# A change to a kernel

A Trainium2 kernel in raw Bass. Each change is traced through the code before it is run; then its result is given, and at the end why.

## The inputs

From the reference program:

~~~python
D_MODEL = 1024
BATCH = 1
SEQ = 128
DEPTH = 2
DEC_BATCH = 1
DEC_SEQ = 512
PAST_LEN = 128
GRID_W = 64
MIX_WIDTH = D_MODEL
CONV_CH = D_MODEL // 4
HYENA_CH = D_MODEL // 4
FOURIER_CH = D_MODEL // 4
HEAD_DIM = 64
N_Q_HEADS = (D_MODEL // 4) // HEAD_DIM
N_KV_HEADS = N_Q_HEADS // 2
Q_PER_KV = N_Q_HEADS // N_KV_HEADS
ATT_CH = N_Q_HEADS * HEAD_DIM
IN_COLS = 2 * CONV_CH + 3 * HYENA_CH + FOURIER_CH + (N_Q_HEADS + 2 * N_KV_HEADS) * HEAD_DIM
CONV_WIDTH = 31
SHORT_WIDTH = 3
HYENA_ORDER = 2
HYENA_EMB = 33
HYENA_FFN = 64
HYENA_DECAY_TARGET = 1e-2
HYENA_FAST_PCT = 0.3
HYENA_SLOW_PCT = 1.5
HYENA_SHIFT = 0.05
WINDOW = 128
ATT_BLOCK = 128
ROPE_BASE = 10000.0
N_GROUPS = 4
EXPERTS_PER_GROUP = 8
N_EXPERTS = N_GROUPS * EXPERTS_PER_GROUP
TOP_K = 2
D_EXPERT = 256
MOE_BLOCK = 256
N_MOD = 6
EPS = 1e-6
NEG_INF = -1e30
kernel_name = "hybrid_prefix_diffusion_trunk_step"
~~~

The reference program's inputs, by name, type and shape:

~~~text
x_prompt: float32 [1, 128, 1024]
x_sample: float32 [1, 512, 1024]
cache_k: float32 [1, 2, 128, 2, 64]
cache_v: float32 [1, 2, 128, 2, 64]
c: float32 [1, 1024]
c_ctx: float32 [1024]
ada_w: float32 [2, 1024, 6144]
ada_b: float32 [2, 6144]
norm1_g: float32 [2, 1024]
norm2_g: float32 [2, 1024]
w_in: float32 [2, 1024, 2048]
conv_dw_w: float32 [2, 31, 256]
conv_dw_b: float32 [2, 256]
conv_ln_g: float32 [2, 256]
conv_ln_b: float32 [2, 256]
hy_short_w: float32 [2, 3, 768]
hy_short_b: float32 [2, 768]
hy_fw1: float32 [2, 33, 64]
hy_fb1: float32 [2, 64]
hy_freq1: float32 [2, 64]
hy_fw2: float32 [2, 64, 64]
hy_fb2: float32 [2, 64]
hy_freq2: float32 [2, 64]
hy_fw3: float32 [2, 64, 1024]
hy_fb3: float32 [2, 1024]
hy_d: float32 [2, 2, 256]
attn_sink: float32 [2, 4]
w_out: float32 [2, 1024, 1024]
router_coarse_w: float32 [2, 1024, 4]
router_coarse_b: float32 [2, 4]
router_fine_w: float32 [2, 1024, 32]
router_fine_b: float32 [2, 32]
exp_gate: float32 [2, 32, 1024, 256]
exp_up: float32 [2, 32, 1024, 256]
exp_down: float32 [2, 32, 256, 1024]
norm_f_g: float32 [1024]
~~~

## The kernel

This version passes the check below. Parts that the changes do not touch are left out, as marked.

~~~python
import numpy as np
import concourse.bass as bass
from concourse import mybir
from contextlib import ExitStack
F32 = mybir.dt.float32
I32 = mybir.dt.int32
U32 = mybir.dt.uint32
ALU = mybir.AluOpType
ACT = mybir.ActivationFunctionType
AX = mybir.AxisListType
P = 128
D = 1024
KC = D // P
LS, LP = 512, 128
T = LS + LP
NT = T // P
DEPTH = 2
CH = 256
TAPS = 31
PAD = TAPS // 2
CONV = LS + PAD + LP
FFN = 64
EMB = 33
HD = 64
NG, EPG, NE, FE = 4, 8, 32, 256
TOPK = 2
SLOTS = 2
GRID_W = 64
EPS = 1e-6
NEG = -1e30
BR = 96
NTHR = -(-T // BR)
NBLK = -(-(T * TOPK + NE * (BR - 1)) // BR // SLOTS) * SLOTS
WSLOT = 6 * D
TWO_PI_HI = 6.28125
TWO_PI_LO = 2.0 * np.pi - TWO_PI_HI
MAGIC = 12582912.0
ROWS = TAPS + 3 + 9 + 3 + 2
R_DWB, R_LNG, R_LNB, R_SW, R_SB, R_HD = TAPS, TAPS + 1, TAPS + 2, TAPS + 3, TAPS + 12, TAPS + 15
def constants():
    c = {}
    f = lambda a: np.ascontiguousarray(a, dtype=np.float32)
    def tile_rows(a):
        return a.reshape(-1, P, a.shape[-1]).transpose(1, 0, 2)
# ... lines 45 to 68 left out
    c["rope"] = f(np.stack([np.tile(np.cos(ang).T, (4, 1)), np.tile(np.sin(ang).T, (4, 1))], axis=1))
# ... lines 70 to 80 left out
    row = lambda n: np.tile(np.arange(n)[None], (P, 1))
    c["iota"] = f(np.concatenate([row(P), val.transpose(0, 2, 1).reshape(P, TOPK * NT)], axis=1))
    return c
def trunk(nc, io, out):
    ctx = ExitStack()
    with ctx:
        def sem(name):
            return ctx.enter_context(nc.semaphore(name))
        words = [0]
        def sb(name, shape, dt=F32):
            return ctx.enter_context(nc.sbuf_tensor(name, shape, dt))
# ... lines 92 to 97 left out
        fwd_p = sb("fwd_p", [P, 1, 2 * LP])
        inv_p = sb("inv_p", [P, 2, LP])
        mix_p = sb("mix_p", [P, 1, 2 * LP])
        mix_c = sb("mix_c", [P, 2, 2 * CH])
        feat = sb("feat", [EMB, T])
        win = sb("win", [P, NT, CH])
        rope = sb("rope", [P, 2, LS])
        sq = sb("sq", [P, 8, P])
        ident, ones, mean_d, mean_c, rot, tri, mask_l, mask_r = [sq[:, i, :] for i in range(8)]
        iota = sb("iota", [P, P + NT * TOPK])
        epsc = sb("epsc", [P, 1])
        c_raw = sb("c_raw", [P, 2, KC])
        c_act = sb("c_act", [P, KC, 2])
        nf = sb("nf", [P, KC])
        ada_b = sb("ada_bs", [P, 6, KC])
        norms = sb("norms", [P, 2, KC])
        prm = sb("prm", [ROWS, CH])
        prmT = sb("prmT", [P, 2, ROWS])
        frow = sb("frow", [4, FFN])
        frowT = sb("frowT", [FFN, 4])
        fw1 = sb("fw1", [EMB, FFN])
        fw2 = sb("fw2", [FFN, FFN])
        fw3_ = sb("fw3", [P, 2 * 2 * CH])
        fw3 = fw3_[0:FFN + 1, :].rearrange("p (a b c) -> p a b c", a=2, b=2)
        brow = sb("brow", [1, 40])
        bcast = sb("bcast", [P, 40])
        wr = sb("wr", [P, KC, 36])
        ckv = sb("ckv", [P, 2, P])
        ckT = sb("ckT", [P, P])
        mods = sb("mods", [P, 6, KC, 2])
        gain = sb("gain", [P, 2, KC, 2])
        WORK = 8192
        work = sb("work", [P, WORK])
        def at(base, off, *dims):
            n = int(np.prod(dims))
            v = base[:, off:off + n]
            if len(dims) == 1:
                return v
            names = "abcd"[:len(dims)]
            return v.rearrange("p (" + " ".join(names) + ") -> p " + " ".join(names),
                               **{x: d for x, d in zip(names[1:], dims[1:])})
# ... lines 139 to 142 left out
        GW = PAD + CONV + PAD
        CW = 3 * LS
# ... lines 145 to 149 left out
        crn = at(work, CW + 2 * GW + 3 * CONV, CONV)
        fX = at(work, WORK - 3840, NT, CH)
        fA = at(work, WORK - 2560, 2, 2, T)
        qraw = at(work, WORK - 2560, 2, T)
        kraw = at(work, WORK - 1280, T)
        vtok = at(work, WORK - 640, NT, P)
        qrope = at(work, 0, 2, LS)
        krope = at(work, 1024, LS)
        prob = at(work, 1536, 4, 512)
        probT = at(work, 3584, 4, 512)
        otok = at(work, 5632, 256)
        ast = sb("ast", [P, 2, 8, 4])
        kvo = sb("kvo", [P, 2, P])
        u = ([yT[:, 2 + c, :] for c in range(2)] + [at(ring[:, 0, :], 4 * D + i * T, T) for i in range(3)]
             + [fw3_[:, 0:T]])
        zs = at(work, 3840, NT, CH)
        ctmp = at(work, 5120, 2, 2, 2, CH)
        h1 = at(work, 2 * T, T)
        h2 = at(work, 3 * T, T)
        fa_ = at(work, 4 * T, T)
        fk_ = at(work, 5 * T, T)
        ftime = at(work, 6 * T, 2, 2, CH)
        fabs = at(work, 6 * T + 1024, 2, 2, CH)
        fsum = at(work, 6 * T + 2048, 2, 2, CH)
        adarow = at(work, 2 * T, 2 * D)
        kspec = at(hflat, 0, 2, NT, CH)
        yspec = at(hflat, 2560, 2, NT, CH)
# ... lines 177 to 187 left out
        R = [0]
        def rt(*dims):
            o = R[0]
            R[0] += int(np.prod(dims))
            return at(yflat, o, *dims)
# ... lines 193 to 202 left out
        top = [rt(NT) for _ in range(2)]
        tidx = rt(NT)
        both = rt(NT + 1, NE)
        before = rt(NT + 1, NE)
# ... lines 207 to 230 left out
        tabs = sb("tabs", [P, 2, NBLK + SLOTS], I32)
        icol = sb("icol", [P, SLOTS, 2], I32)
        ps = ctx.enter_context(nc.psum_tensor("ps", [P, 8, 512], F32))
        H_dram = nc.dram_tensor("h_scratch", (T, D), F32, kind="Internal").ap()
        K_dram = nc.dram_tensor("k_scratch", (2, P, 2 * NT * CH), F32, kind="Internal").ap()
        Y_dram = nc.dram_tensor("y_scratch", (T * TOPK, D), F32, kind="Internal").ap()
# ... lines 237 to 239 left out
        set_up = sem("set_up")
# ... lines 241 to 256 left out
        row_ev = sem("row_ev")
        ada_t = sem("ada_t")
        par_mm = sem("par_mm")
        par_ev = sem("par_ev")
        mods_ok = sem("mods_ok")
# ... lines 262 to 295 left out
        kv_out = sem("kv_out")
# ... lines 297 to 410 left out
        I_CONV, I_FOUR, I_ATT, I_HY, I_OUT = 8, 9, 10, 11, 12
        ITEMS = 14
        def wait_item(eng, i):
            eng.wait_ge(w_full[i % SLOTS], 16 * (i // SLOTS))
        def slot(i, *dims):
            return at(ring[:, i % SLOTS, :], 0, *dims)
        GRP = ((0, LS), (LS, T))
        def tap(m, j):
            r = R_SW + 3 * j + m // 2
            return prmT[:, m % 2, r:r + 1]
        def last_of_layer(eng, name):
            eng.drain().then_inc(arrived, 1)
            eng.wait_ge(go[name], 1)
            eng.sem_clear(go[name])
        block = ctx.enter_context(nc.Block())
        @block.sync
        def _(sp):
# ... lines 428 to 431 left out
            def ada_first(l, i):
                sp.dma_start(slot(i, WSLOT), io["ada_w"][l].rearrange("(p k) n -> p k n", k=KC)[:, i, :]).then_inc(ada_in[i], 16)
            def table(dst, name):
                full = dst[:, :] if len(dst.shape) == 2 else dst[:, :, :]
                sp.dma_start(full, io["c_" + name]).then_inc(const_in, 16)
# ... lines 437 to 444 left out
            with sp.Fori(0, DEPTH) as l:
# ... lines 446 to 476 left out
                with sp.Fori(0, turns) as j:
                    for s in range(SLOTS):
# ... lines 479 to 481 left out
                        for q, name in ((0, "exp_gate"), (1, "exp_up")):
                            src = io[name].rearrange("l e (p k) f -> (l e) p (k f)", k=KC)
                            sp.dma_start(gw[:, q, :], src[l * NE + e]).then_inc(wg_full[s], 16)
                        if s == 0:
                            sp.wait_ge(xg_in[1], 16)
                        src = io["exp_down"].rearrange("l e (p k) f -> (l e) p (k f)", k=2)
                        sp.dma_start(gw[:, 2, :], src[l * NE + e]).then_inc(wd_full[s], 16)
                for s in range(SLOTS):
                    sp.wait_ge(y_out[s], turns * 16 + 16)
# ... lines 491 to 496 left out
                for i in range(SLOTS):
                    ada_first(DEPTH - 1, i)
                sp.wait_ge(kv_out, 32)
                sp.wait_ge(arrived, 4)
                sp.sem_clear(layer_range)
# ... lines 502 to 504 left out
            for t in range(NT):
                sp.wait_ge(hs_ev, 2 * t + 2)
                dst = out["y_sample"][0, t * P:(t + 1) * P, :] if t < 4 else out["y_prompt"][0]
                sp.dma_start(dst, work[:, t * D:(t + 1) * D]).then_inc(out_st, 16)
            for i in range(SLOTS):
                sp.wait_ge(ada_in[i], 16 * (DEPTH + 1))
            sp.wait_ge(out_st, 16 * NT)
        @block.gpsimd
        def _(pool):
            pool.dma_start(c_raw[:, 0, :], io["c"][0].rearrange("(p k) -> p k", k=KC)).then_inc(cond_in, 16)
            pool.dma_start(c_raw[:, 1, :], io["c_ctx"].rearrange("(p k) -> p k", k=KC)).then_inc(cond_in, 16)
            pool.dma_start(nf[:, :], io["norm_f_g"].rearrange("(p k) -> p k", k=KC)).then_inc(cond_in, 16)
            pool.memset(epsc[:, :], EPS).then_inc(set_up, 1)
            def parameters(l):
                for dst, src in (
                        (frow[0:1, :], io["hy_fb1"][l].rearrange("(a c) -> a c", a=1)),
                        (frow[1:2, :], io["hy_freq1"][l].rearrange("(a c) -> a c", a=1)),
                        (frow[2:3, :], io["hy_fb2"][l].rearrange("(a c) -> a c", a=1)),
                        (frow[3:4, :], io["hy_freq2"][l].rearrange("(a c) -> a c", a=1)),
                        (fw1[:, :], io["hy_fw1"][l]),
                        (fw2[:, :], io["hy_fw2"][l]),
                        (fw3_[0:FFN, :], io["hy_fw3"][l]),
                        (fw3_[FFN:FFN + 1, :],
                         io["hy_fb3"][l].rearrange("(a c) -> a c", a=1))):
                    pool.dma_start(dst, src).then_inc(fpar_in, 16)
                for dst, src in (
                        (ada_b[:, :, :], io["ada_b"][l].rearrange("(a p k) -> p a k", a=6, k=KC)),
                        (norms[:, 0, :], io["norm1_g"][l].rearrange("(p k) -> p k", k=KC)),
                        (norms[:, 1, :], io["norm2_g"][l].rearrange("(p k) -> p k", k=KC)),
                        (prm[0:TAPS, :], io["conv_dw_w"][l]),
                        (prm[R_DWB:R_DWB + 1, :], io["conv_dw_b"][l].rearrange("(a c) -> a c", a=1)),
                        (prm[R_LNG:R_LNG + 1, :], io["conv_ln_g"][l].rearrange("(a c) -> a c", a=1)),
                        (prm[R_LNB:R_LNB + 1, :], io["conv_ln_b"][l].rearrange("(a c) -> a c", a=1)),
                        (prm[R_SW:R_SW + 9, :], io["hy_short_w"][l].rearrange("j (g c) -> (j g) c", c=CH)),
                        (prm[R_SB:R_SB + 3, :], io["hy_short_b"][l].rearrange("(g c) -> g c", c=CH)),
                        (prm[R_HD:R_HD + 2, :], io["hy_d"][l]),
                        (brow[:, 0:4], io["attn_sink"][l].rearrange("(a c) -> a c", a=1)),
                        (brow[:, 4:8], io["router_coarse_b"][l].rearrange("(a c) -> a c", a=1)),
                        (brow[:, 8:40], io["router_fine_b"][l].rearrange("(a c) -> a c", a=1)),
                        (ckv[:, 0, :], io["cache_k"][0, l].rearrange("t h d -> t (h d)")),
                        (ckv[:, 1, :], io["cache_v"][0, l].rearrange("t h d -> t (h d)"))):
                    pool.dma_start(dst, src).then_inc(par_in, 16)
            def router_weights(l):
                for n0, n1, name in ((0, NG, "router_coarse_w"), (NG, NG + NE, "router_fine_w")):
                    pool.dma_start(wr[:, :, n0:n1], io[name][l].rearrange("(p k) n -> p k n", k=KC)).then_inc(par_in, 16)
            def modulate_context(n, xn_sem, hc_sem):
                for k in range(KC):
                    pool.wait_ge(xn_sem, k + 1)
                    nc.gpsimd.tensor_scalar(hT[:, k, LS:T], hT[:, k, LS:T], gain[:, n, k, 1:2], mods[:, 3 * n, k, 1:2],
                                            ALU.mult, ALU.add).then_inc(hc_sem, 1)
            parameters(0)
            router_weights(0)
            with pool.Fori(0, DEPTH) as l:
                for o in range(2):
                    for t in range(NT):
                        pool.wait_ge(hy_abs, NT * o + t + 1)
                        g = 0 if t < 4 else 1
                        if t == 0 and o:
                            pool.wait_ge(hy_norm, 1)
                        if t in (0, 4):
                            last = pool.tensor_copy(fsum[:, g, :, :], fabs[:, t % 2, :, :])
                        else:
                            last = pool.tensor_tensor(fsum[:, g, :, :], fsum[:, g, :, :], fabs[:, t % 2, :, :], ALU.add)
                        last.then_inc(hy_sum, 1)
                        pool.wait_ge(hy_sum, 7 * o + t + 1)
                    for g in range(2):
                        pool.tensor_tensor(fsum[:, g, 0, :], fsum[:, g, 0, :], fsum[:, g, 1, :], ALU.add).then_inc(hy_sum, 1)
                pool.wait_ge(mods_ok, 2)
                modulate_context(0, xn0, hc0)
                pool.wait_ge(at_ev, 8)
                for q, name in ((0, "state_k"), (1, "state_v")):
                    pool.dma_start(out[name][0, l].rearrange("t h d -> t (h d)"), kvo[:, q, :]).then_inc(kv_out, 16)
                modulate_context(1, xn1, hc1)
                for s in range(SLOTS):
                    pool.dma_start(xg[:, s, :], io["x_prompt"][0]).then_inc(y_out[s], 16)
                parameters(DEPTH - 1)
                pool.wait_ge(ro_mm, 1)
                router_weights(DEPTH - 1)
                for s in range(SLOTS):
                    pool.wait_ge(y_out[s], 16)
                for q in range(2):
                    pool.wait_ge(hs_st[q], 16 * ((NT + 1 - q) // 2))
                pool.wait_ge(ro_tok, 1)
                turns = pool.value_load(nturn[0:1, 0:1], min_val=1, max_val=NBLK // 2)
                def gather_rows(s):
                    pool.indirect_dma_start(
                        xg[0:BR, s, :], None, H_dram[:, :],
                        bass.IndirectOffsetOnAxis(ap=icol[0:BR, s, 0:1].bitcast(U32), axis=0),
                        bounds_check=T - 1, oob_is_err=False).then_inc(xg_in[s], 16)
# ... lines 594 to 607 left out
                        pool.sem_inc(pool_nop)
                        pool.wait_ge(xt_mm[s], j + 1)
                        pool.sem_inc(pool_nop)
                        gather_rows(s)
                        pool.wait_ge(ye_a[s], j + 2)
                        pool.sem_inc(pool_nop)
                        pool.wait_ge(ye_d[s], j + 2)
                        pool.sem_inc(pool_nop)
                        pool.indirect_dma_start(
                            Y_dram[:, :], bass.IndirectOffsetOnAxis(ap=icol[0:BR, s, 1:2].bitcast(U32), axis=0),
                            ye[0:BR, s, :], None,
                            bounds_check=T * TOPK - 1, oob_is_err=False).then_inc(y_out[s], 16)
                pool.wait_ge(kv_out, 32)
                for s in range(SLOTS):
                    pool.wait_ge(xg_in[s], turns * 16 + 16)
                    pool.sem_inc(pool_nop)
                    pool.wait_ge(y_out[s], turns * 16 + 16)
                    pool.sem_inc(pool_nop)
                pool.dma_reset(layer_range)
                last_of_layer(pool, "pool")
            pool.wait_ge(par_in, 16 * 17 * (DEPTH + 1))
            pool.wait_ge(fpar_in, 16 * 8 * (DEPTH + 1))
        @block.tensor
        def _(pe):
            mm = nc.tensor.matmul
            def group(k, n, lhsT_of, tile_s, tile_p, rhs=hT):
                mm(tile_s, lhsT_of(k), rhs[:, k, 0:LS], start=(k == 0), stop=(k == n - 1))
                return mm(tile_p, lhsT_of(k), rhs[:, k, LS:T], start=(k == 0), stop=(k == n - 1))
            def mean_square(ss_sem, ms_sem):
                pe.wait_ge(ss_sem, KC - 1)
                mm(ps[:, 0, :], mean_d, hT[:, 0, 0:LS], start=True, stop=True)
                mm(ps[:, 1, 0:LP], mean_d, hT[:, 0, LS:T], start=True, stop=True).then_inc(ms_sem, 1)
            pe.wait_ge(x_in, 48)
            for t in range(NT):
                if t >= 2:
                    pe.wait_ge(xT_in, 2 * (t - 1))
                for k in range(KC):
                    last = nc.tensor.transpose(ps[:, 4 * (t % 2) + k // 4, (k % 4) * P:(k % 4 + 1) * P],
                                               work[:, t * D + k:(t + 1) * D:KC], ident)
                last.then_inc(xT_mm, 1)
            pe.wait_ge(xT_in, 2 * NT)
            pe.wait_ge(c_ready, 1)
            with pe.Fori(0, DEPTH) as l:
                def ada(k):
                    if k < SLOTS:
                        pe.wait_ge(ada_in[k], l * 16 + 16)
                    else:
                        wait_item(pe, k)
                    w = slot(k, 6 * D)
                    for b in range(4):
                        for g in range(3):
                            col = 2 * D * g + 512 * b
                            last = mm(ps[32 * g:32 * g + 2, 4 + b, :], c_act[:, k, :], w[:, col:col + 512],
                                      start=(k == 0), stop=(k == KC - 1))
                    last.then_inc(w_used, 1)
                def filter_rows(o):
                    for t in range(NT):
                        n = NT * o + t
                        if t >= 2:
                            pe.wait_ge(hy_raw, n - 1)
                        mm(ps[:, t % 2, :], h2[0:FFN + 1, t * P:(t + 1) * P], fw3[:, :, o, :],
                           start=True, stop=True).then_inc(hy_f, 1)
                def filter_spectrum(o):
                    pe.wait_ge(hy_eo, NT * (o + 1))
                    for q in range(2):
# ... lines 673 to 694 left out
                pe.wait_ge(const_in, 16 * 9)
                nc.tensor.transpose(ps[0:FFN, 2, 0:4], frow[:, :], ident[0:4, 0:4]).then_inc(row_mm, 1)
                mm(ps[0:FFN, 0, :], fw1[:, :], feat[:, 0:LS], start=True, stop=True)
                mm(ps[0:FFN, 1, 0:LP], fw1[:, :], feat[:, LS:T], start=True, stop=True).then_inc(hy_m1, 1)
# ... lines 699 to 709 left out
                pe.wait_ge(hy_rn, 1)
                filter_rows(1)
                ada(6)
                pe.wait_ge(par_in, l * (16 * 17) + 16 * 17)
                filter_spectrum(1)
                pe.wait_ge(hy_ke, 8)
                for c in range(2):
                    nc.tensor.transpose(ps[:, 3, c * ROWS:(c + 1) * ROWS], prm[:, c * P:(c + 1) * P], ident[0:ROWS, 0:ROWS])
                mm(ps[:, 3, 104:144], ones[0:1, :], brow[:, :], start=True, stop=True)
                nc.tensor.transpose(ps[:, 3, 144:272], ckv[:, 0, :], ident).then_inc(par_mm, 1)
                ada(7)
                pe.wait_ge(hy_rn, 2)
                for g in range(3):
                    pe.wait_ge(row_ev, g + 1)
                    for a in range(2):
                        for q in range(KC):
                            o = (a * KC + q) * 2
                            last = nc.tensor.transpose(ps[:, g, o:o + 2],
                                                       adarow[32 * g:32 * g + 2, a * D + q:(a + 1) * D:KC],
                                                       ident[32 * g:32 * g + 2, 32 * g:32 * g + 2])
                    last.then_inc(ada_t, 1)
                wait_item(pe, I_CONV)
                pe.wait_ge(par_ev, 3)
                pe.wait_ge(mods_ok, 4)
                w = slot(I_CONV, KC, 512)
                for c in range(2):
                    for m in (2 + c, c):
                        for k in range(KC):
                            if c == 0 and m == 2:
                                pe.wait_ge(h_s[0], k + 1)
                                pe.wait_ge(hc0, k + 1)
                            last = group(k, KC, lambda k: w[:, k, m * P:(m + 1) * P], ps[:, m, :], ps[:, 4 + m, 0:LP])
                        last.then_inc(cv_mm, 1)
                wait_item(pe, I_FOUR)
                w = slot(I_FOUR, KC, CH)
                pe.wait_ge(cv_glu, 2)
# ... lines 746 to 789 left out
                for m in range(3):
                    pe.wait_ge(at_ev, 4 if m < 2 else 6)
                    src = qraw[:, m, 0:LS] if m < 2 else kraw[:, 0:LS]
                    mm(ps[:, m, :], rot, src, start=True, stop=True).then_inc(at_rot, 1)
                pe.wait_ge(cv_tap, 2 * TAPS)
                for c in range(2):
# ... lines 796 to 800 left out
                def hyena_tile(m, k0, k1):
                    if m and k0 == 0:
                        pe.wait_ge(hy_uc, m + 1)
                    for k in range(k0, k1):
                        last = mm(ps[:, 7, :], w_hy[:, k, m * P:(m + 1) * P], hT[:, k, 0:LS],
                                  start=(k == 0), stop=(k == KC - 1))
                    if k1 == KC:
                        last.then_inc(hy_u, 1)
# ... lines 809 to 822 left out
                def score(i, h):
                    if i > 0:
                        pe.wait_ge(at_exp, 4 * (i - 1) + h + 1)
                    p0, m = HD * (h // 2), h % 2
                    if i < 4:
                        lo, hi = max(i - 1, 0), min(i + 2, 4)
                        mm(ps[:, h, 0:P], qraw[p0:p0 + HD, m, i * P:(i + 1) * P], ckT[p0:p0 + HD, :], start=True, stop=True)
                        last = mm(ps[:, h, P:P + (hi - lo) * P], qrope[p0:p0 + HD, m, i * P:(i + 1) * P],
                                  krope[p0:p0 + HD, lo * P:hi * P], start=True, stop=True)
                    else:
                        last = mm(ps[:, h, 0:P], qraw[p0:p0 + HD, m, LS:T], kraw[p0:p0 + HD, LS:T], start=True, stop=True)
                    last.then_inc(at_s, 1)
# ... lines 835 to 923 left out
                def rows_of_h(t):
                    if t >= 2:
                        pe.wait_ge(hs_ev, 2 * (t - 1))
                    for k in range(KC):
                        last = nc.tensor.transpose(ps[:, 4 + 2 * (t % 2) + k // 4, (k % 4) * P:(k % 4 + 1) * P],
                                                   hT[:, k, t * P:(t + 1) * P], ident)
                    last.then_inc(hs_mm, 1)
# ... lines 931 to 947 left out
                def rows_in(s):
                    for k in range(KC):
                        last = nc.tensor.transpose(ps[:, k // 4, (k % 4) * P:(k % 4 + 1) * P],
                                                   xg[:, s, k * P:(k + 1) * P], ident)
                    return last
# ... lines 953 to 997 left out
            for t in range(NT):
                if t >= 2:
                    pe.wait_ge(hs_ev, 2 * (t - 1))
                for k in range(KC):
                    if t == 0:
                        pe.wait_ge(h0, k + 1)
                    last = nc.tensor.transpose(ps[:, 2 + 2 * (t % 2) + k // 4, (k % 4) * P:(k % 4 + 1) * P],
                                               hT[:, k, t * P:(t + 1) * P], ident)
                last.then_inc(hs_mm, 1)
        @block.scalar
        def _(act):
            A = nc.scalar.activation
            def squares(ready, step_, base, sq_sem):
                for k in range(KC):
                    act.wait_ge(ready, base + step_ * k)
                    A(hT[:, k, :], xT[:, k, :], ACT.Square).then_inc(sq_sem, 1)
            def root(ms_sem, rt_sem):
                act.wait_ge(ms_sem, 1)
                A(rms[:, 0:LS], ps[:, 0, :], ACT.Sqrt, bias=epsc[:, :]).then_inc(rt_sem, 1)
                A(rms[:, LS:T], ps[:, 1, 0:LP], ACT.Sqrt, bias=epsc[:, :]).then_inc(rt_sem, 1)
            def modulate(n, xn_sem, h_sem):
                for k in range(KC):
                    act.wait_ge(xn_sem, k + 1)
                    A(hT[:, k, 0:LS], hT[:, k, 0:LS], ACT.Identity, scale=gain[:, n, k, 0:1],
                      bias=mods[:, 3 * n, k, 0:1]).then_inc(h_sem, 1)
            for t in range(NT):
                act.wait_ge(xT_mm, t + 1)
                for q in range(2):
                    A(xT[:, 4 * q:4 * q + 4, t * P:(t + 1) * P],
                      ps[:, 4 * (t % 2) + q, :].rearrange("p (k t) -> p k t", k=4), ACT.Copy).then_inc(xT_in, 1)
            act.wait_ge(cond_in, 16 * 3)
            for g in range(2):
                last = A(c_act[:, :, g], c_raw[:, g, :], ACT.Silu)
            last.then_inc(c_ready, 1)
            act.wait_ge(set_up, 1)
            act.wait_ge(xT_in, 2 * NT)
            with act.Fori(0, DEPTH):
                squares(xT_in, 0, 2 * NT, sq0)
                root(ms0, rt0)
                act.wait_ge(hy_a1, 1)
                A(h1[0:FFN, :], fa_[0:FFN, :], ACT.Sin).then_inc(hy_s1, 1)
                act.wait_ge(hy_a2, 1)
                A(h2[0:FFN, :], fa_[0:FFN, :], ACT.Sin).then_inc(hy_s2, 1)
                for o in range(2):
                    for t in range(NT):
                        n = NT * o + t
                        act.wait_ge(hy_eo, n + 1)
# ... lines 1045 to 1047 left out
                    if o:
                        act.wait_ge(k_out, 16)
                    for q in range(2):
                        act.wait_ge(hy_k, 3 * o + q + 1)
                        A(knew[:, q, 0:4, :], ps[:, 2 * q:2 * q + 2, :].rearrange("p b (f c) -> p (b f) c", f=2), ACT.Copy) \
                            .then_inc(hy_ke, 1)
                    act.wait_ge(hy_k, 3 * o + 3)
                    for q in range(2):
                        A(knew[:, q, 4, :], ps[:, 0, q * CH:(q + 1) * CH], ACT.Copy).then_inc(hy_ke, 1)
                    act.wait_ge(hy_ke, 4 * (o + 1))
                    act.dma_start(K_dram[o], knew.rearrange("p q t c -> p (q t c)")).then_inc(k_out, 16)
                act.wait_ge(w_used, KC)
                A(adarow[0:2, :], ps[0:2, 4:8, :].rearrange("p b c -> p (b c)"), ACT.Copy).then_inc(row_ev, 1)
                act.wait_ge(mods_ok, 2)
                modulate(0, xn_s[0], h_s[0])
                for c in range(2):
                    act.wait_ge(cv_mm, 2 * c + 1)
                    for (a, b), bank in ((GRP[0], 2 + c), (GRP[1], 6 + c)):
                        last = A(sig[:, c, a:b], ps[:, bank, 0:b - a], ACT.Sigmoid)
                    last.then_inc(cv_sig, 1)
                for t in range(NT):
                    act.wait_ge(fo_x, t + 1)
                    A(fX[:, t, :], ps[:, t, 0:CH], ACT.Copy).then_inc(fo_xe, 1)
                for c in range(2):
                    for q in range(2):
                        act.wait_ge(fo_a, 2 * c + q + 1)
                        A(fA[:, c, q, 0:LS], ps[:, (5 + 2 * c + q) % 8, :], ACT.Copy).then_inc(fo_ae, 1)
                for c in range(2):
                    act.wait_ge(fo_a, 5 + c)
                    A(fA[:, c, :, LS:T], ps[:, 1 + c, 0:CH].rearrange("p (q t) -> p q t", q=2), ACT.Copy) \
                        .then_inc(fo_ae, 1)
                act.wait_ge(k_out, 32)
                for m in range(2):
                    act.wait_ge(fo_b, m + 1)
                    A(yT[:, 4 + m, 0:LS], ps[:, 3 + m, :], ACT.Copy).then_inc(yc_ok, 1)
                    A(yT[:, 4 + m, LS:T], ps[:, 5 + m, 0:LP], ACT.Copy).then_inc(yc_ok, 1)
                for m in range(2):
                    act.wait_ge(at_mm, m + 1)
# ... lines 1086 to 1089 left out
                act.wait_ge(at_mm, 3)
                A(kraw[:, 0:LS], ps[:, 4, :], ACT.Copy).then_inc(at_ev, 1)
                A(kraw[:, LS:T], ps[:, 5, 0:LP], ACT.Copy).then_inc(at_ev, 1)
                act.wait_ge(at_mm, 4)
                A(vtok[:, 0:4, :], ps[:, 6, :].rearrange("p (t c) -> p t c", t=4), ACT.Copy).then_inc(at_ev, 1)
                act.wait_ge(at_mm, 5)
                A(vtok[:, 4, :], ps[:, 7, P:2 * P], ACT.Copy)
                A(kvo[:, :, :], ps[:, 7, 0:256].rearrange("p (q c) -> p q c", q=2), ACT.Copy).then_inc(at_ev, 1)
                act.wait_ge(ln_ctr, 2)
                for c in range(2):
# ... lines 1100 to 1105 left out
                act.wait_ge(ln_var, 1)
                A(crs[:, 0:LS], ps[:, 5, :], ACT.Sqrt, bias=epsc[:, :]).then_inc(ln_rt, 1)
                A(crs[:, LS:CONV], ps[:, 4, 0:CONV - LS], ACT.Sqrt, bias=epsc[:, :]).then_inc(ln_rt, 1)
                for c in range(2):
                    act.wait_ge(ln_out, c + 1)
                    for (a, b), o in ((GRP[0], 0), (GRP[1], PAD)):
                        A(yT[:, c, a:b], acc[:, c, a + o:b + o], ACT.Silu, scale=prmT[:, c, R_LNG:R_LNG + 1],
                          bias=prmT[:, c, R_LNB:R_LNB + 1]).then_inc(ya_ok, 1)
                def exponentials(i):
                    nk = (3, 4, 4, 3, 1)[i]
                    act.wait_ge(at_max, i + 1)
                    A(ast[:, i % 2, 3, :], ast[:, i % 2, 2, :], ACT.Exp)
                    for h in range(4):
                        if i > 0:
                            act.wait_ge(at_t, 4 * (i - 1) + h + 1)
                        A(prob[:, h, 0:nk * P], ps[:, h, 0:nk * P], ACT.Exp, bias=ast[:, i % 2, 1, h:h + 1], scale=HD ** -0.5,
                          accum_out=ast[:, i % 2, 4, h:h + 1]).then_inc(at_exp, 1)
                def middle_tap(m):
                    act.wait_ge(hy_u, m + 2)
                    A(u[m][:, 0:LS], ps[:, 7, :], ACT.Identity, scale=tap(m, 1), bias=tap(m, 3)).then_inc(hy_u1, 1)
                middle_tap(0)
                act.wait_ge(ya_ok, 4)
                exponentials(0)
                for i in range(NT):
                    nk = (3, 4, 4, 3, 1)[i]
                    for h in range(4):
                        act.wait_ge(at_t, 4 * i + h + 1)
                        if i > 0 and h == 0:
                            act.wait_ge(at_pv, i)
                        A(probT[:, h, 0:nk * P], ps[:, 4 + h % 2, 0:nk * P], ACT.Copy).then_inc(at_te, 1)
                    if i + 1 < NT:
                        exponentials(i + 1)
# ... lines 1138 to 1141 left out
                for o in range(2):
                    for c in range(2):
                        act.wait_ge(hy_zt, 2 * o + c + 1)
                        A(zs[:, 0:4, c * P:(c + 1) * P], ps[:, c, :].rearrange("p (t c) -> p t c", t=4), ACT.Copy)
                        A(zs[:, 4, c * P:(c + 1) * P], ps[:, 2 + c, 0:P], ACT.Copy).then_inc(hy_z, 1)
                squares(x_mid, 2, 2, sq1)
                root(ms1, rt1)
# ... lines 1149 to 1151 left out
                for t in range(NT):
# ... lines 1153 to 1155 left out
                    for q in range(2):
                        A(htok[:, t % 2, 512 * q:512 * q + 512], ps[:, 4 + 2 * (t % 2) + q, :], ACT.Copy).then_inc(hs_ev, 1)
                act.wait_ge(ro_sub2, 1)
                A(emx[:, :], ediff[:, :], ACT.Exp).then_inc(ro_exp2, 1)
# ... lines 1160 to 1165 left out
                def rows_out(s):
                    for q in range(2):
                        A(xe[:, s, 4 * q:4 * q + 4, :], ps[:, q, :].rearrange("p (k t) -> p k t", k=4)[:, :, 0:BR], ACT.Copy) \
                            .then_inc(xe_ok[s], 1)
                act.wait_ge(xt_mm[0], 1)
                rows_out(0)
                with act.Fori(0, turns) as j:
                    for s in range(SLOTS):
                        act.wait_ge(g_mm[s], j + 1)
                        A(sg[:, s, :], ps[:, 2, 0:2 * BR], ACT.Silu).then_inc(sg_ok[s], 1)
                        act.wait_ge(xt_mm[1 - s], j + 1 if s == 0 else j + 2)
                        rows_out(1 - s)
                        act.wait_ge(y_mm[s], j * 2 + 2)
                        act.wait_ge(y_out[s], j * 16 + 16)
                        A(ye[0:BR, s, 0:512], ps[0:BR, 6, :], ACT.Copy).then_inc(ye_a[s], 1)
                for s in range(SLOTS):
                    act.wait_ge(y_out[s], turns * 16 + 16)
                for t in range(NT):
                    act.wait_ge(yc_in[t % 2], 16 * (t // 2 + 1))
                    if t >= 2:
                        act.wait_ge(yc_mm, t - 1)
                    A(ysum[:, t % 2, :], ycomb[:, t % 2, 0, :], ACT.Copy, scale=wgt[0][:, t:t + 1]).then_inc(yc_first, 1)
                last_of_layer(act, "act")
            squares(xT_in, 0, 2 * NT, sq0)
            root(ms0, rt0)
            for k in range(KC):
                act.wait_ge(xn0, k + 1)
                A(hT[:, k, :], hT[:, k, :], ACT.Copy, scale=nf[:, k:k + 1]).then_inc(h0, 1)
            for t in range(NT):
                act.wait_ge(hs_mm, t + 1)
                for q in range(2):
                    A(work[:, t * D:(t + 1) * D].rearrange("p (c k) -> p k c", k=KC)[:, 4 * q:4 * q + 4, :],
                      ps[:, 2 + 2 * (t % 2) + q, :].rearrange("p (k c) -> p k c", k=4), ACT.Copy).then_inc(hs_ev, 1)
        @block.vector
        def _(dve):
            V = nc.vector
            chain = [0]
            def step(ins):
                chain[0] += 1
                ins.then_inc(dchain, 1)
                dve.wait_ge(dchain, chain[0])
            def bc(ap, n):
                return ap.rearrange("p (a b) -> p a b", b=1).to_broadcast([P, ap.shape[1], n])
            def row(ap, n):
                return ap.rearrange("p (b a) -> p b a", b=1).to_broadcast([P, n, ap.shape[1]])
            def add_square(k, sq_sem, ss_sem):
                dve.wait_ge(sq_sem, k + 1)
                if k >= 2:
                    dve.wait_ge(ss_sem, k - 1)
                V.tensor_tensor(hT[:, 0, :], hT[:, 0, :], hT[:, k, :], ALU.add).then_inc(ss_sem, 1)
            def normalise(rt_sem, xn_sem):
                dve.wait_ge(rt_sem, 2)
                step(V.reciprocal(rinv[:, :], rms[:, :]))
                for k in range(KC):
                    V.tensor_tensor(hT[:, k, :], xT[:, k, :], rinv[:, :], ALU.mult).then_inc(xn_sem, 1)
            def residual(t):
                dve.wait_ge(yc_mm, t + 1)
                for k in range(KC):
                    x = xT[:, k, t * P:(t + 1) * P]
                    g = 0 if t < 4 else 1
                    V.scalar_tensor_tensor(out=x, in0=ps[:, 2 * (t % 2) + k // 4, (k % 4) * P:(k % 4 + 1) * P],
                                           scalar=mods[:, 5, k, g:g + 1], in1=x, op0=ALU.mult, op1=ALU.add) \
                        .then_inc(x_new, 1)
            with dve.Fori(0, DEPTH):
# ... lines 1230 to 1233 left out
                def sine_argument(done):
                    a, k = fa_[0:FFN, :], fk_[0:FFN, :]
                    step(V.tensor_scalar(k, a, 1 / (2 * np.pi), MAGIC, ALU.mult, ALU.add))
                    step(V.tensor_scalar(k, k, -MAGIC, None, ALU.add))
                    step(V.scalar_tensor_tensor(out=a, in0=k, scalar=-TWO_PI_HI, in1=a, op0=ALU.mult, op1=ALU.add))
                    step(V.scalar_tensor_tensor(out=a, in0=k, scalar=-float(TWO_PI_LO), in1=a, op0=ALU.mult, op1=ALU.add))
                    V.tensor_scalar(a, a, 3.1415925, -3.1415925, ALU.min, ALU.max).then_inc(done, 1)
# ... lines 1241 to 1250 left out
                for o in range(2):
                    for t in range(NT):
# ... lines 1253 to 1263 left out
                        if t in (0, 4):
                            step(V.tensor_tensor(evod[:, t, 0, :], f[:, 0, :], f[:, 1, :], ALU.add))
                            step(V.tensor_copy(f[0:1, 0, :], evod[0:1, t, 0, :]))
                            V.memset(f[0:1, 1, :], 0.0).then_inc(hy_eo, 1)
                        else:
                            V.tensor_tensor(evod[:, t, 0, :], f[:, 0, :], f[:, 1, :], ALU.add).then_inc(hy_eo, 1)
                    dve.wait_ge(hy_norm, o + 1)
                    step(V.tensor_scalar(rnorm[:, o, :], ps[:, 1, 0:4], EPS, None, ALU.add))
                    V.reciprocal(rnorm[:, o, :], rnorm[:, o, :]).then_inc(hy_rn, 1)
                dve.wait_ge(par_mm, 1)
                V.tensor_copy(prmT[:, :, :], ps[:, 3, 0:2 * ROWS].rearrange("p (c r) -> p c r", c=2)).then_inc(par_ev, 1)
                V.tensor_copy(bcast[:, :], ps[:, 3, 104:144]).then_inc(par_ev, 1)
                V.tensor_copy(ckT[:, :], ps[:, 3, 144:272]).then_inc(par_ev, 1)
                def shift_scale_gate(g):
                    dve.wait_ge(ada_t, g + 1)
                    V.tensor_tensor(mods[:, 2 * g:2 * g + 2, :, :].rearrange("p a k g -> p (a k) g"),
                                    ps[:, g, 0:32].rearrange("p (a g) -> p a g", g=2),
                                    bc(ada_b[:, 2 * g:2 * g + 2, :].rearrange("p a k -> p (a k)"), 2), ALU.add).then_inc(mods_ok, 1)
                def norm_gain(n, ready):
                    dve.wait_ge(mods_ok, ready)
                    V.scalar_tensor_tensor(out=gain[:, n, :, :], in0=mods[:, 3 * n + 1, :, :], scalar=1.0,
                                           in1=bc(norms[:, n, :], 2), op0=ALU.add, op1=ALU.mult).then_inc(mods_ok, 1)
                dve.wait_ge(row_ev, 1)
                V.tensor_copy(adarow[32:34, :], ps[32:34, 4:8, :].rearrange("p b c -> p (b c)")).then_inc(row_ev, 1)
                shift_scale_gate(0)
                norm_gain(0, 1)
                V.tensor_copy(adarow[64:66, :], ps[64:66, 4:8, :].rearrange("p b c -> p (b c)")).then_inc(row_ev, 1)
                shift_scale_gate(1)
                shift_scale_gate(2)
                norm_gain(1, 4)
                dve.wait_ge(xn0, KC)
                for c in range(2):
                    V.memset(glu[:, c, 0:PAD], 0.0)
                    V.memset(glu[:, c, PAD + LS:2 * PAD + LS], 0.0)
                    last = V.memset(glu[:, c, GW - PAD:GW], 0.0)
                step(last)
                for c in range(2):
                    dve.wait_ge(cv_sig, c + 1)
                    dve.wait_ge(cv_mm, 2 * c + 2)
                    V.tensor_tensor(glu[:, c, PAD:PAD + LS], ps[:, c, :], sig[:, c, 0:LS], ALU.mult)
                    V.tensor_tensor(glu[:, c, 2 * PAD + LS:2 * PAD + T], ps[:, 4 + c, 0:LP], sig[:, c, LS:T],
                                    ALU.mult).then_inc(cv_glu, 1)
                dve.wait_ge(cv_glu, 2)
                for j in range(TAPS):
                    for c in range(2):
                        if j == 0:
                            V.tensor_scalar(acc[:, c, :], glu[:, c, j:j + CONV], prmT[:, c, j:j + 1],
                                            prmT[:, c, R_DWB:R_DWB + 1], ALU.mult, ALU.add).then_inc(cv_tap, 1)
                        else:
                            dve.wait_ge(cv_tap, 2 * j + c - 1)
                            V.scalar_tensor_tensor(out=acc[:, c, :], in0=glu[:, c, j:j + CONV], scalar=prmT[:, c, j:j + 1],
                                                   in1=acc[:, c, :], op0=ALU.mult, op1=ALU.add).then_inc(cv_tap, 1)
                for m in range(3):
                    src, dst = (qraw[:, m, 0:LS], qrope[:, m, :]) if m < 2 else (kraw[:, 0:LS], krope[:, :])
                    dve.wait_ge(at_rot, m + 1)
                    V.tensor_tensor(ps[:, m, :], ps[:, m, :], rope[:, 1, :], ALU.mult)
                    step(V.tensor_tensor(dst, src, rope[:, 0, :], ALU.mult))
                    V.tensor_tensor(dst, dst, ps[:, m, :], ALU.add).then_inc(at_rope, 1)
                def outer_tap(m, which, src, dst):
                    n = src.shape[-1]
                    a, b = (1, 0) if which == 0 else (0, 1)
                    return V.scalar_tensor_tensor(out=dst[:, a:n - b], in0=src[:, b:n - a], scalar=tap(m, which),
                                                  in1=dst[:, a:n - b], op0=ALU.mult, op1=ALU.add)
                def outer_taps(m):
                    dve.wait_ge(hy_u1, m + 2)
                    step(outer_tap(m, 0, ps[:, 7, :], u[m][:, 0:LS]))
                    outer_tap(m, 2, ps[:, 7, :], u[m][:, 0:LS]).then_inc(hy_uc, 1)
# ... lines 1331 to 1347 left out
                def divide(i):
                    dve.wait_ge(at_exp, 4 * i + 4)
                    step(V.tensor_tensor(ast[:, i % 2, 6, :], ast[:, i % 2, 3, :], ast[:, i % 2, 4, :], ALU.add))
                    step(V.reciprocal(ast[:, i % 2, 7, :], ast[:, i % 2, 6, :]))
                    dve.wait_ge(at_pv, i + 1)
                    V.tensor_tensor(otok.rearrange("p (h c) -> p h c", h=4), ps[:, 6, 0:256].rearrange("p (h c) -> p h c", h=4),
                                    bc(ast[:, i % 2, 7, :], HD), ALU.mult).then_inc(at_o, 1)
                def maximum(i):
                    nk = (3, 4, 4, 3, 1)[i]
# ... lines 1357 to 1418 left out
                step(V.tensor_reduce(gmax[:, :], lc, AX.X, ALU.max))
                V.tensor_tensor(gt[:, :, :], lc, bc(gmax[:, :], NG), ALU.subtract).then_inc(ro_sub, 1)
                step(V.tensor_tensor(goh[:, :, :], lc, bc(gmax[:, :], NG), ALU.is_lt))
                step(V.scalar_tensor_tensor(out=goh[:, :, :], in0=goh[:, :, :], scalar=1000.0, in1=row(iota[:, 0:NG], NT),
# ... lines 1423 to 1475 left out
                step(V.tensor_tensor(ohs[:, :, :], row(iota[:, 0:BR], 2 * NT), bc(sr, BR), ALU.is_equal))
                V.tensor_tensor(ohb[:, :, :], ohb[:, :, :], bc(iota[:, P:P + 2 * NT], NBLK + SLOTS), ALU.mult).then_inc(ro_1h, 1)
                dve.wait_ge(ro_tm, 1)
                step(V.tensor_scalar(tabz[0:BR, :], ps[0:BR, 2, 0:NBLK + SLOTS], 0.0, 8192.0, ALU.is_equal, ALU.mult))
# ... lines 1480 to 1513 left out
INPUTS = ("x_prompt x_sample cache_k cache_v c c_ctx ada_w ada_b norm1_g norm2_g w_in conv_dw_w conv_dw_b "
# ... lines 1515 to 1517 left out
OUTPUTS = {"y_prompt": (1, LP, D), "y_sample": (1, LS, D), "state_k": (1, DEPTH, LP, 2, HD),
           "state_v": (1, DEPTH, LP, 2, HD)}
def program(nc, arrays):
    io = {}
    for name, a in arrays.items():
        io[name] = nc.dram_tensor("in_" + name, a.shape, mybir.dt.from_np(a.dtype), kind="ExternalInput").ap()
    out = {n: nc.dram_tensor("out_" + n, s, F32, kind="ExternalOutput").ap() for n, s in OUTPUTS.items()}
    trunk(nc, io, out)
def kernel(**inputs):
    import concourse.bacc as bacc
    from concourse.bass_utils import run_bass_kernel_spmd
    arrays = {n: np.ascontiguousarray(inputs[n]) for n in INPUTS}
    arrays.update({"c_" + n: a for n, a in constants().items()})
    nc = bacc.Bacc("TRN2", target_bir_lowering=False, num_devices=1)
    program(nc, arrays)
    r = run_bass_kernel_spmd(nc, [{"in_" + n: a for n, a in arrays.items()}], core_ids=[0])
    return tuple(r.results[0]["out_" + n] for n in OUTPUTS)
~~~

## The check

Each version is built for the chip and then run in the instruction-level simulator with its race detector on. The run must end, and the outputs must be finite and agree with the reference within bounds. A version can fail by a data race, a semaphore race, a deadlock, NaN or inf, wrong values, a read of memory that it has not written, or a refusal by the build. The simulator fills memory that was never written with NaN and refuses most reads of bytes that still belong to an earlier tile.

## Change 1, to the kernel above

~~~diff
--- before.py
+++ after.py
@@ -107,11 +107,13 @@
         iota = sb("iota", [P, P + NT * TOPK])
         epsc = sb("epsc", [P, 1])
         c_raw = sb("c_raw", [P, 2, KC])
-        c_act = sb("c_act", [P, KC, 2])
+        c_act = sb("c_act", [P, KC, 32])
         nf = sb("nf", [P, KC])
         ada_b = sb("ada_bs", [P, 6, KC])
         norms = sb("norms", [P, 2, KC])
-        prm = sb("prm", [ROWS, CH])
+        prm_ = sb("prm", [P, CH])
+        prm = prm_[0:ROWS, :]
+        kvo = prm_.rearrange("p (q c) -> p q c", q=2)
         prmT = sb("prmT", [P, 2, ROWS])
         frow = sb("frow", [4, FFN])
         frowT = sb("frowT", [FFN, 4])
@@ -159,7 +161,6 @@
         probT = at(work, 3584, 4, 512)
         otok = at(work, 5632, 256)
         ast = sb("ast", [P, 2, 8, 4])
-        kvo = sb("kvo", [P, 2, P])
         u = ([yT[:, 2 + c, :] for c in range(2)] + [at(ring[:, 0, :], 4 * D + i * T, T) for i in range(3)]
              + [fw3_[:, 0:T]])
         zs = at(work, 3840, NT, CH)
@@ -514,6 +515,7 @@
             pool.dma_start(c_raw[:, 0, :], io["c"][0].rearrange("(p k) -> p k", k=KC)).then_inc(cond_in, 16)
             pool.dma_start(c_raw[:, 1, :], io["c_ctx"].rearrange("(p k) -> p k", k=KC)).then_inc(cond_in, 16)
             pool.dma_start(nf[:, :], io["norm_f_g"].rearrange("(p k) -> p k", k=KC)).then_inc(cond_in, 16)
+            pool.memset(c_act[:, :, :], 0.0)
             pool.memset(epsc[:, :], EPS).then_inc(set_up, 1)
             def parameters(l):
                 for dst, src in (
@@ -569,7 +571,7 @@
                         pool.wait_ge(hy_sum, 7 * o + t + 1)
                     for g in range(2):
                         pool.tensor_tensor(fsum[:, g, 0, :], fsum[:, g, 0, :], fsum[:, g, 1, :], ALU.add).then_inc(hy_sum, 1)
-                pool.wait_ge(mods_ok, 2)
+                pool.wait_ge(mods_ok, 3)
                 modulate_context(0, xn0, hc0)
                 pool.wait_ge(at_ev, 8)
                 for q, name in ((0, "state_k"), (1, "state_v")):
@@ -577,6 +579,7 @@
                 modulate_context(1, xn1, hc1)
                 for s in range(SLOTS):
                     pool.dma_start(xg[:, s, :], io["x_prompt"][0]).then_inc(y_out[s], 16)
+                pool.wait_ge(kv_out, 32)
                 parameters(DEPTH - 1)
                 pool.wait_ge(ro_mm, 1)
                 router_weights(DEPTH - 1)
@@ -617,7 +620,6 @@
                             Y_dram[:, :], bass.IndirectOffsetOnAxis(ap=icol[0:BR, s, 1:2].bitcast(U32), axis=0),
                             ye[0:BR, s, :], None,
                             bounds_check=T * TOPK - 1, oob_is_err=False).then_inc(y_out[s], 16)
-                pool.wait_ge(kv_out, 32)
                 for s in range(SLOTS):
                     pool.wait_ge(xg_in[s], turns * 16 + 16)
                     pool.sem_inc(pool_nop)
@@ -654,10 +656,10 @@
                     else:
                         wait_item(pe, k)
                     w = slot(k, 6 * D)
-                    for b in range(4):
-                        for g in range(3):
-                            col = 2 * D * g + 512 * b
-                            last = mm(ps[32 * g:32 * g + 2, 4 + b, :], c_act[:, k, :], w[:, col:col + 512],
+                    for b in range(3):
+                        for g in range(4):
+                            col = D * g + 512 * b if b < 2 else 4 * D + 512 * g
+                            last = mm(ps[32 * g:32 * g + 32, 4 + b, :], c_act[:, k, :], w[:, col:col + 512],
                                       start=(k == 0), stop=(k == KC - 1))
                     last.then_inc(w_used, 1)
                 def filter_rows(o):
@@ -719,18 +721,18 @@
                 nc.tensor.transpose(ps[:, 3, 144:272], ckv[:, 0, :], ident).then_inc(par_mm, 1)
                 ada(7)
                 pe.wait_ge(hy_rn, 2)
-                for g in range(3):
-                    pe.wait_ge(row_ev, g + 1)
-                    for a in range(2):
-                        for q in range(KC):
-                            o = (a * KC + q) * 2
-                            last = nc.tensor.transpose(ps[:, g, o:o + 2],
-                                                       adarow[32 * g:32 * g + 2, a * D + q:(a + 1) * D:KC],
-                                                       ident[32 * g:32 * g + 2, 32 * g:32 * g + 2])
-                    last.then_inc(ada_t, 1)
+                pe.wait_ge(row_ev, 1)
+                for q in range(KC):
+                    last = nc.tensor.transpose(ps[:, q // 4, (q % 4) * P:(q % 4 + 1) * P], adarow[:, q:D:KC], ident)
+                last.then_inc(ada_t, 1)
+                pe.wait_ge(row_ev, 3)
+                pe.wait_ge(par_ev, 3)
+                for q in range(KC):
+                    last = nc.tensor.transpose(ps[:, 2 + q // 4, (q % 4) * P:(q % 4 + 1) * P], adarow[:, D + q:2 * D:KC], ident)
+                last.then_inc(ada_t, 1)
                 wait_item(pe, I_CONV)
                 pe.wait_ge(par_ev, 3)
-                pe.wait_ge(mods_ok, 4)
+                pe.wait_ge(mods_ok, 9)
                 w = slot(I_CONV, KC, 512)
                 for c in range(2):
                     for m in (2 + c, c):
@@ -1026,10 +1028,10 @@
                     A(xT[:, 4 * q:4 * q + 4, t * P:(t + 1) * P],
                       ps[:, 4 * (t % 2) + q, :].rearrange("p (k t) -> p k t", k=4), ACT.Copy).then_inc(xT_in, 1)
             act.wait_ge(cond_in, 16 * 3)
+            act.wait_ge(set_up, 1)
             for g in range(2):
                 last = A(c_act[:, :, g], c_raw[:, g, :], ACT.Silu)
             last.then_inc(c_ready, 1)
-            act.wait_ge(set_up, 1)
             act.wait_ge(xT_in, 2 * NT)
             with act.Fori(0, DEPTH):
                 squares(xT_in, 0, 2 * NT, sq0)
@@ -1057,8 +1059,8 @@
                     act.wait_ge(hy_ke, 4 * (o + 1))
                     act.dma_start(K_dram[o], knew.rearrange("p q t c -> p (q t c)")).then_inc(k_out, 16)
                 act.wait_ge(w_used, KC)
-                A(adarow[0:2, :], ps[0:2, 4:8, :].rearrange("p b c -> p (b c)"), ACT.Copy).then_inc(row_ev, 1)
-                act.wait_ge(mods_ok, 2)
+                A(adarow[:, 0:D], ps[:, 4:6, :].rearrange("p b c -> p (b c)"), ACT.Copy).then_inc(row_ev, 1)
+                act.wait_ge(mods_ok, 3)
                 modulate(0, xn_s[0], h_s[0])
                 for c in range(2):
                     act.wait_ge(cv_mm, 2 * c + 1)
@@ -1274,23 +1276,28 @@
                 V.tensor_copy(prmT[:, :, :], ps[:, 3, 0:2 * ROWS].rearrange("p (c r) -> p c r", c=2)).then_inc(par_ev, 1)
                 V.tensor_copy(bcast[:, :], ps[:, 3, 104:144]).then_inc(par_ev, 1)
                 V.tensor_copy(ckT[:, :], ps[:, 3, 144:272]).then_inc(par_ev, 1)
-                def shift_scale_gate(g):
-                    dve.wait_ge(ada_t, g + 1)
-                    V.tensor_tensor(mods[:, 2 * g:2 * g + 2, :, :].rearrange("p a k g -> p (a k) g"),
-                                    ps[:, g, 0:32].rearrange("p (a g) -> p a g", g=2),
-                                    bc(ada_b[:, 2 * g:2 * g + 2, :].rearrange("p a k -> p (a k)"), 2), ALU.add).then_inc(mods_ok, 1)
+                def add_bias(part, p0, p1, bank, r):
+                    src = ps[p0:p1, bank:bank + 2, :].rearrange("p b (q r) -> p (b q) r", r=P)[:, :, r:r + 2]
+                    bias = ada_b[p0:p1, part, :].rearrange("p (k a) -> p k a", a=1).to_broadcast([p1 - p0, KC, 2])
+                    V.tensor_tensor(mods[p0:p1, part, :, :], src, bias, ALU.add).then_inc(mods_ok, 1)
                 def norm_gain(n, ready):
                     dve.wait_ge(mods_ok, ready)
                     V.scalar_tensor_tensor(out=gain[:, n, :, :], in0=mods[:, 3 * n + 1, :, :], scalar=1.0,
                                            in1=bc(norms[:, n, :], 2), op0=ALU.add, op1=ALU.mult).then_inc(mods_ok, 1)
                 dve.wait_ge(row_ev, 1)
-                V.tensor_copy(adarow[32:34, :], ps[32:34, 4:8, :].rearrange("p b c -> p (b c)")).then_inc(row_ev, 1)
-                shift_scale_gate(0)
-                norm_gain(0, 1)
-                V.tensor_copy(adarow[64:66, :], ps[64:66, 4:8, :].rearrange("p b c -> p (b c)")).then_inc(row_ev, 1)
-                shift_scale_gate(1)
-                shift_scale_gate(2)
-                norm_gain(1, 4)
+                for i in range(2):
+                    V.tensor_copy(adarow[:, D + 512 * i:D + 512 * (i + 1)], ps[:, 6, :]).then_inc(row_ev, 1)
+                dve.wait_ge(ada_t, 1)
+                add_bias(0, 0, P, 0, 0)
+                add_bias(1, 0, P, 0, 32)
+                norm_gain(0, 2)
+                add_bias(2, 0, P, 0, 64)
+                add_bias(3, 0, P, 0, 96)
+                dve.wait_ge(ada_t, 2)
+                for part in (4, 5):
+                    for i in range(2):
+                        add_bias(part, 64 * i, 64 * i + 64, 2, 32 * (2 * (part - 4) + i))
+                norm_gain(1, 9)
                 dve.wait_ge(xn0, KC)
                 for c in range(2):
                     V.memset(glu[:, c, 0:PAD], 0.0)
~~~

### Trace

1. The hunks in order.
 - Allocations: `c_act` goes from [P, KC, 2] to [P, KC, 32]. `prm` becomes rows 0:48 of `prm_` [P, 256]. `kvo` becomes a [P, 2, 128] view of `prm_`, and its own buffer goes.
 - Pool: a memset of `c_act`; `mods_ok` wait 2 to 3; the `kv_out` wait moves before `parameters(DEPTH - 1)`.
 - PE `ada`: banks 4 to 6, four quadrants, 32 rows each.
 - PE transposes: 8 into banks 0, 1, then 8 into banks 2, 3; waits on `row_ev` 1 and 3, `par_ev` 3, `mods_ok` 9.
 - ACT: `set_up` wait moves before the Silu; one copy of banks 4:6; `mods_ok` 3.
 - DVE: two copies of bank 6, eight `add_bias`, gain waits 2 and 9.

2. Space. `c_act` grows from 64 to 1024 bytes a partition, +960. The removed `kvo` gives back 1024. `prm` already reserved 1024 bytes on every partition. Net is -64 bytes.

3. Does ACT write `c_act` before the memset ends? `pool.memset(c_act[:, :, :], 0.0)` has no increment; the next one, `pool.memset(epsc[:, :], EPS).then_inc(set_up, 1)`, has. The Trainium skill's GPSIMD reference warns that consecutive Pool instructions are no barrier between cores. It also says that a core starts N+1 after its share of N, and that completion needs all eight cores. So completion of the `epsc` memset covers every core's share of `c_act`. ACT's `act.wait_ge(set_up, 1)` now precedes the Silu writes, and PE waits for `c_ready`. Columns 0 and 1 hold the conditions and 2 to 31 hold zero.

4. `ada`, columns. b=0: g=0..3 read D*g, that is 0, 1024, 2048, 3072. b=1 adds 512. b=2: 4096, 4608, 5120, 5632, and the last ends at 6144 = 6*D. Every part is covered once. Each output is 32 partitions by 512 fp32, one bank.

5. Do the groups clear each other's bits? Each (bank, quadrant) pair holds one group: 3 banks × 4 quadrants, with `start` only at k=0. The skill's PSUM page gives the zero region as bank × written quadrants, so none touches another. Output start 96 is new. The TensorE page lists 0/32/64/96 as output starts, and 96:128 stays inside. All 128 rows of banks 4, 5 and 6 are written, so full-height reads meet no unwritten memory.

6. `adarow` covers work words 1280 to 3328, now on all partitions instead of rows 0:2, 32:34, 64:66. Could that hit `h2`, at 1920 to 2560, including its row 64? The old `adarow[64:66, :]` already crossed row 64 over those columns. ACT writes after `act.wait_ge(w_used, KC)`, whose last increment comes from `ada(7)`, behind `filter_rows(1)` on PE; matmuls complete in program order. `fa_` and `fk_`, in the second half, were consumed before `h2` existed. Any full-height tile there was overlapped by the old rows too. The omitted views are not guessed at.

7. Transposes, first set. Row 32g+c, column n of `adarow[:, 0:D]` holds part g, element n, condition c. `adarow[:, q:D:KC]` has 128 columns n=q+8j and lands at partition j. That is the `(p k)` layout of `ada_b`. q=0: bank 0, columns 0:128; q=5: bank 1, columns 128:256; q=7: bank 1, columns 384:512. `add_bias` views two banks as (b q) r, eight blocks of 128, and takes r:r+2 with r = 0, 32, 64, 96 for parts 0 to 3. Correct.

8. Second set: is copying bank 6 twice a mistake? Row 0 holds part 4 elements 0..511 and row 32 elements 512..1023. Column D+q+8j for j<64 comes from the first copy at q+8j; for j≥64 it comes from the second at q+8(j-64). Partition 64+i needs element 8(64+i)+q = 512+8i+q, which is row 32's value at 8i+q. `add_bias(4, 64, 128, 2, 32)` reads exactly that. Part 5 uses r=64 and 96. The duplication is what fills the upper half.

9. `add_bias` operands. `src` is [64 or 128, 8, 2] in PSUM, one PSUM input. `bias` is an SBUF broadcast with the same start partition, and the output is fp32 SBUF. Legal.

10. PSUM turnover. Banks 0 and 1: `hy_ke` 8 covers ACT's reads and `hy_rn` 2 DVE's norm read. Bank 2: also `hy_ke` 8. Bank 3 holds the parameter transposes read by DVE; the new `pe.wait_ge(par_ev, 3)` stands before the first write. DVE's adds on banks 0, 1 run beside PE writes to banks 2, 3, and DVE reads bank 6 beside PE on banks 0, 1. ACT reads 4 and 5 and DVE starts after `row_ev` 1. No bank is shared.

11. `row_ev`: ACT gives 1; DVE waits for 1, then gives 2 and 3. PE waits 1, then 3. DVE reaches its copies after `par_mm`, issued before PE's waits. There is no cycle, and only ACT can supply the first increment.

12. `mods_ok`: parts 0, 1 give 1, 2; gain 0 waits 2 and gives 3; parts 2, 3 give 4, 5; four half adds give 6 to 9; gain 1 waits 9 and gives 10. ACT and Pool need gain 0 and shift 0: 3 suffices. PE's 9 means that all reads of banks 0 to 3 are over before the convolution writes. It also follows `row_ev` 3, so banks 4 to 6 are free. Gain 1 is used after `xn1`, later DVE work. `glu` (words 1536 to 2906) is cleared after `ada_t` 2, when PE has read `adarow`.

13. `kvo` over `prm`. ACT writes `kvo` after `at_mm` 5, from PE behind the `prm` transposes; those followed the full `par_in` count. Pool stores `kvo` after `at_ev` 8. Is `prm` reloaded under those stores? `pool.wait_ge(kv_out, 32)` now precedes `parameters(DEPTH - 1)`, and 32 is both DMAs' full total. The removed late wait is on the same engine in the same turn, so the reset at the layer's end is still behind it. Layer 1 repeats this. `prm_.rearrange` is called on the tensor handle; the printed lines do not say more about that call.

14. Weighing. No fault was met: values map correctly, counts reach every wait, and each reused bank or buffer has its wait. The riskiest new access is the reload of `prm` over `kvo` while its stores run, closed by the moved `pool.wait_ge(kv_out, 32)`. Next is the write to bank 3, closed by `par_ev` 3. Remaining doubt is the builder's view of partition 96 and of the handle's rearrange. The forecast is a pass.

Verdict before the run: it passes the check (chance of passing: 83 in 100).

### Result

The version passed the check.

## Why change 1 passed

A near version was refused by the build:

~~~text
AssertionError: ran out of SBUF while allocating tensor tabs (dt.int32[128, 2, 48]); need 384B, have 344B (base=229000, top=229344)
  line 1538, in kernel: program(nc, arrays)
  line 1531, in program: trunk(nc, io, out)
  line 231, in trunk: tabs = sb("tabs", [P, 2, NBLK + SLOTS], I32)
  line 91, in sb: return ctx.enter_context(nc.sbuf_tensor(name, shape, dt))
~~~

From that version to this one:

~~~diff
--- before.py
+++ after.py
@@ -112,5 +112,7 @@
         ada_b = sb("ada_bs", [P, 6, KC])
         norms = sb("norms", [P, 2, KC])
-        prm = sb("prm", [ROWS, CH])
+        prm_ = sb("prm", [P, CH])
+        prm = prm_[0:ROWS, :]
+        kvo = prm_.rearrange("p (q c) -> p q c", q=2)
         prmT = sb("prmT", [P, 2, ROWS])
         frow = sb("frow", [4, FFN])
@@ -160,5 +162,4 @@
         otok = at(work, 5632, 256)
         ast = sb("ast", [P, 2, 8, 4])
-        kvo = sb("kvo", [P, 2, P])
         u = ([yT[:, 2 + c, :] for c in range(2)] + [at(ring[:, 0, :], 4 * D + i * T, T) for i in range(3)]
              + [fw3_[:, 0:T]])
@@ -579,4 +580,5 @@
                 for s in range(SLOTS):
                     pool.dma_start(xg[:, s, :], io["x_prompt"][0]).then_inc(y_out[s], 16)
+                pool.wait_ge(kv_out, 32)
                 parameters(DEPTH - 1)
                 pool.wait_ge(ro_mm, 1)
@@ -619,5 +621,4 @@
                             ye[0:BR, s, :], None,
                             bounds_check=T * TOPK - 1, oob_is_err=False).then_inc(y_out[s], 16)
-                pool.wait_ge(kv_out, 32)
                 for s in range(SLOTS):
                     pool.wait_ge(xg_in[s], turns * 16 + 16)
~~~

The easiest place to break is the new sharing of `prm_`. `prm` is rows 0:48 of it, and `kvo` is a view of all 128 rows. Three uses follow each other in a layer: PE transposes `prm`, ACT copies new keys and values into `kvo`, and Pool stores `kvo` and then reloads `prm`. The added `pool.wait_ge(kv_out, 32)` stands before `parameters(DEPTH - 1)`. It asks for both stores' full 16, so the reload cannot overwrite bytes still being read. That rule comes from the Trainium skill's DMA page: only the full count means that a DMA is done. No run shows the kernel without that wait (not run).

The near version shows why the bytes are shared. There `kvo = sb("kvo", [P, 2, P])` still took 1024 bytes a partition beside `prm`'s 1024. With `c_act` at [P, KC, 32], 960 bytes larger, `tabs` needed 384 bytes and had 344, so it was 40 short; `icol` needs 16 more. Dropping the separate `kvo` frees 1024. `prm_` costs nothing extra, because a 48-row tensor already reserves its bytes on all 128 partitions.

The trace in hindsight. The forecast was right. Step 13 decided it: the moved `pool.wait_ge(kv_out, 32)` separates the stores from the reload. Step 2's count, +960 and -1024 for a net of -64, agrees with the message, since returning 1024 bytes covers the 40 missing for `tabs` and 16 for `icol`. It did not total the space, which the printed lines do not allow.

The extent of `glu` in step 12 and the place of `at_mm` 5 behind the transposes in step 13 rest on left-out lines. The result settles both doubts of step 14 for the builder: it accepts output rows 96:128 and `prm_.rearrange` on the handle. A simulator pass leaves the chip open.

To carry over. When a change widens one SBUF tensor and pays by laying a staging buffer over a parameter buffer, count the bytes per partition, since few rows still reserve all 128, and check that the stores' full completion count is awaited before the parameters are reloaded.
